# A change to a kernel

A Trainium2 kernel in raw Bass. Each change is traced through the code before it is run; then its result is given, and at the end why.

## The inputs

From the reference program:

~~~python
D_MODEL = 1024
BATCH = 1
SEQ = 256
DEPTH = 2
N_EVEN = (DEPTH + 1) // 2
N_ODD = DEPTH // 2
POOL_WINDOWS = (2, 4, 8, 16)
POOL_GROUPS = 4
POOL_WIDTH = D_MODEL // 2
POOL_GDIM = POOL_WIDTH // POOL_GROUPS
SGU_GROUPS = 4
SGU_WIDTH = D_MODEL // 2
SGU_GDIM = SGU_WIDTH // SGU_GROUPS
SGU_CHUNK = 128
EVEN_IN = POOL_WIDTH + 2 * SGU_WIDTH
EVEN_MIX = POOL_WIDTH + SGU_WIDTH
NSA_HEADS = 8
NSA_KV_GROUPS = 2
NSA_HPG = NSA_HEADS // NSA_KV_GROUPS
NSA_HEAD_DIM = 64
NSA_WIDTH = NSA_HEADS * NSA_HEAD_DIM
NSA_KV_WIDTH = NSA_KV_GROUPS * NSA_HEAD_DIM
CMP_BLOCK = 32
CMP_STRIDE = 16
CMP_HIDDEN = 128
SEL_BLOCK = 64
SEL_TOPK = 16
WINDOW = 512
Q_BLOCK = 128
FORCE_SCORE = 1.0e4
ROPE_THETA = 500000.0
ROPE_DIM = NSA_HEAD_DIM // 4
RET_HEADS = 4
RET_HEAD_DIM = 128
RET_WIDTH = RET_HEADS * RET_HEAD_DIM
RET_CHUNK = 128
RET_THETA = 10000.0
ODD_IN = NSA_WIDTH + 6 * NSA_KV_WIDTH + 3 * NSA_HEADS + 4 * RET_WIDTH
ODD_MIX = NSA_WIDTH + RET_WIDTH
NEG_INF = -1.0e30
N_MOD = 9
def setup_inputs(seed=0):
    out = dict(first_inputs(seed))
    for name, value in second_inputs(seed + 1).items():
        if name != "x":
            out[name + "_2"] = value
    return out
def setup_inputs(seed=0):
    import zlib
    import numpy as np
    out = dict(_drawn_inputs(seed))
    spreads = {}
    factors = {'ev_sgu_ln_g': 2.706,
     'ev_sgu_ln_b': 6.956,
     'od_cmp_k_pos': 8.0,
     'norm_g_2': 4.208,
     'da_subln_2': 8.0,
     'ga_q_norm_2': 8.0,
     'ga_k_norm_2': 8.0}
    for name, (base, spread) in spreads.items():
        noise = np.random.default_rng([zlib.crc32(name.encode()), seed]).standard_normal(out[name].shape)
        drawn = base * np.exp(spread * noise) if base else spread * noise
        out[name] = __import__('jax').numpy.asarray(drawn.astype(out[name].dtype))
    for name, factor in factors.items():
        out[name] = (out[name] * factor).astype(out[name].dtype)
    return out
~~~

## The kernel

This version passes the check below. Parts that the changes do not touch are left out, as marked.

~~~python
from collections import namedtuple
from contextlib import ExitStack
import numpy as np
import concourse.bass as bass
from concourse import mybir
P = 128
D = 1024
KD = D // P
T = 256
T2 = 2 * T
F = 2816
KF = F // P
# ... lines 13 to 15 left out
NADA = 9 * D // 256
NEG = -1.0e30
LAMBDA_INIT = 0.2
GU, DOWN = 2 * 11, 16
def SEG(blocks):
    return blocks, BLK, 2
# ... lines 22 to 29 stand in the diff
def plan():
    loads, done, ada = [0] * SLOTS, 0, 0
    starts = []
    for seg, (blocks, size, tiles) in enumerate(SEGMENTS):
        starts.append(len(SIZES))
        for b in range(blocks):
# ... lines 36 to 41 left out
            ORDER.append(("w", seg, n))
            if b == 1:
                for j in range(FILL.get(seg, 0)):
                    slot = (n + 1 + j % 2) % SLOTS
                    loads[slot] += 1
                    ORDER.append(("ada", ada, slot, loads[slot], len(ADA_SEG) + 1))
                    ADA_SEG[ada] = seg
                    ada += 1
        GEMV_AT[seg] = ada
        ada += GEMV.get(seg, 0)
    return starts
# ... lines 53 to 59 stand in the diff
def lin(table, n, i):
    return table[n] if isinstance(i, int) else i * (table[n + SLOTS] - table[n]) + table[n]
VEC_COLS = {}
_at = 0
for _name, _n in [("mix_pre", 16), ("mix_post", 16), ("ffn_pre", 16), ("ffn_post", 16), ("norm_g", 96),
                  ("pool_scale", 4), ("sgu_g", 4), ("sgu_b", 4), ("gn_g", 4), ("subln", 1), ("q_norm", 1),
                  ("k_norm", 1), ("ada_b", 144), ("c", 16), ("eps6", 1), ("eps5", 1), ("f_nsa", 1),
# ... lines 67 to 73 left out
for _name, _n in [("mask", 128), ("mask_c", 30), ("decay", 4 * 256), ("count", 64)]:
# ... lines 75 to 78 left out
def SEGS():
    n = {"L0": 4, "L1": 8, "L2": 14}.get(STOP)
    return SEGMENTS if n is None else SEGMENTS[:n] + [(2, SEGMENTS[n][1])]
Mark = namedtuple("Mark", "sem n")
def build(nc, A, out):
    fp32, f32r, i32 = mybir.dt.float32, mybir.dt.float32r, mybir.dt.int32
    ACT, ALU, AX = mybir.ActivationFunctionType, mybir.AluOpType, mybir.AxisListType.X
    MUL, ADD, SUB = ALU.mult, ALU.add, ALU.subtract
    ds = bass.ds
    with ExitStack() as ctx:
# ... lines 89 to 100 left out
        ACC = sb("acc", [P, T2])
        DIAG = sb("diag", [P, T2])
        VEC = sb("VEC", [P, NVEC])
        MOD = sb("MOD", [P, 144, 2])
# ... lines 105 to 110 left out
        BANK = [ctx.enter_context(nc.psum_tensor(f"bank{n}", [P, 512], fp32)) for n in range(8)]
# ... lines 112 to 119 left out
        def vec(name, a=0, n=None):
            at, size = VEC_COLS[name]
            return VEC[:, at + a:at + (size if n is None else a + n)]
# ... lines 123 to 140 left out
        def program(pe=None, act=None, dve=None, pool=None, sp=None):
            count = dict.fromkeys(names, 0)
            NV, NS, NT, NG = nc.vector, nc.scalar, nc.tensor, nc.gpsimd
            def up(name, n=1):
                count[name] += n
                return Mark(sems[name], count[name])
            def now(name):
                return Mark(sems[name], count[name])
            held_acc = [None]
            split = [0]
            def run(eng, blocks, unit, body, head=0):
                n, end = split[0], split[0] + blocks
                for _ in range(head):
                    body(0, n)
                    n += unit
                steps = (end - n - 2) // SLOTS
                if steps >= 2:
                    with eng.Fori(0, steps) as i:
                        for j in range(0, SLOTS, unit):
                            body(i, n + j)
                    n += SLOTS * steps
                while n < end:
                    body(0, n)
                    n += unit
            def load_weights():
                holds = [None] * SLOTS
                def load(slot, src, size, n_sem, n_count, dst_i=None):
                    if n_sem is not None:
                        sp.wait_ge(sems[n_sem], n_count)
                    sp.dma_start(RAW[slot][:, 0:size], src).then_inc(sems[f"w_in{slot}"], 16)
                stop = {"L0": 4, "L1": 8, "L2": 14}.get(STOP)
                n8 = nd = 0
                for seg, (blocks, size, tiles) in enumerate(SEGMENTS):
                    if stop is not None and seg > stop:
                        break
                    base = STARTS[seg]
                    src, at = (A["w_main"], n8) if size == BLK else (A["w_down"], nd)
                    if size == BLK:
                        n8 += blocks
                    else:
                        nd += blocks
                    def one(b):
                        slot = (base + b) % SLOTS
                        load(slot, src[at + b], size, *(holds[slot] or (None, 0)))
                        holds[slot] = ("tile_done", DONE[base + b])
                    for b in range(2):
                        one(b)
                    for x in ORDER:
                        if x[0] == "ada" and x[1] in FILLS[seg]:
                            slot = x[2]
                            load(slot, A["w_ada"][x[1]], BLK, *(holds[slot] or (None, 0)))
# ... lines 192 to 199 stand in the diff
                                sp.wait_ge(sems["ada_sum"], i * 32 * gemv + used)
                            src = A["w_ada"][ds(i * 2 * gemv + (GEMV_AT[seg] + gemv * t + h // 2), 1)].rearrange("a p n -> p (a n)")
                            sp.dma_start(HALVES[h % 2][:, :], src[:, h % 2 * (BLK // 2):(h % 2 + 1) * (BLK // 2)])\
# ... lines 203 to 212 stand in the diff
                            for j in range(SLOTS):
                                slot = (base + b + j) % SLOTS
                                sp.wait_ge(sems["tile_done"], lin(DONE, base + b + j - SLOTS, i))
                                sp.dma_start(RAW[slot][:, 0:size],
# ... lines 217 to 230 stand in the diff
                    act.wait_ge(sems[f"w_in{slot}"], lin(ARRIVED, n, i) * 16)
                    NS.activation(WHI[n % 2][:, 0:size], RAW[slot][:, 0:size], ACT.Copy).then_inc(sems["w_hi"], 1)
            def split_lo(i, n):
                if n < NBLK:
                    slot, size = n % SLOTS, SIZES[n]
# ... lines 236 to 274 left out
            def clear_sum(N):
                z = up("dve_step")
# ... lines 277 to 280 left out
            def add_square(i, s0, step, index, k, buf, N):
                first = isinstance(i, int) and not index
# ... lines 283 to 285 left out
                NV.tensor_tensor(YY[:, 0:N], YY[:, 0:N], SQ[buf][:, 0:N], ADD).then_inc(sems["sq_sum"], 1)
# ... lines 287 to 291 left out
                NV.tensor_tensor(GG[:, 0:N], GG[:, 0:N], DIAG[:, 0:N], ADD).then_inc(sems["gg_sum"], 1)
                dve.wait_ge(sems["hg"], i * step + (s0[1] + index + 1))
                NV.tensor_tensor(HG[:, 0:N], HG[:, 0:N], TMP[0][:, 0:N], ADD).then_inc(sems["hg_sum"], 1)
            def put_out(i, s0, step, index, dst, bank, buf, N, gains, k=None):
# ... lines 296 to 298 left out
                first = isinstance(i, int) and not index
# ... lines 300 to 312 left out
            def linear(blocks, N, dst, ready=(None,), gains=None, after=None, base=None):
                (n0, e0), s0 = base or here(), (count["sq"], count["sq_sum"], count["evac"])
                squares = gains is not None
                zero = clear_sum(N) if squares else None
                def at(i, n, per=2):
                    return 2 * (n - n0)
                if on(pe, None if ready[0] else after):
                    def body(i, n):
                        if n == n0 + 1 and isinstance(i, int) and ready[0] is not None:
                            return
                        pe.wait_ge(sems["w_lo"], lin(range(1, NBLK + 1), n, i))
                        banks = [BANK[2 * ((n - n0) % 2) + m] for m in range(2)]
                        if n - n0 >= 2:
                            pe.wait_ge(sems["evac"], i * 8 + (e0 + at(i, n) - 2))
                        if n == n0 and isinstance(i, int) and ready[0] is not None:
                            return first_blocks(N, n, ready, after)
                        for m in range(2):
                            three(banks[m], N, n, HN, m * P, KD, 2 * P).then_inc(sems["tile_done"], 1)
                    run(pe, blocks, 1, body, head=0 if base else 2)
                if on(act, now("gain") if squares and count["gain"] else None):
                    def body(i, n):
                        for m in range(2):
                            t = at(i, n) + m
                            act.wait_ge(sems["tile_done"], i * 8 + (DONE[n] - 1 + m))
                            put_out(i, s0, 8, t, dst[:, ds(i * 8 + t, 1), 0:N], BANK[2 * ((n - n0) % 2) + m], m, N, gains, t)
                        split_hi(i, n + 2)
                    run(act, blocks, 1, body, head=0 if base else 2)
                if on(dve, zero):
                    def body(i, n):
                        if squares:
                            for m in range(2):
                                add_square(i, s0, 8, at(i, n) + m, at(i, n) + m, m, N)
                        split_lo(i, n + 2)
                    run(dve, blocks, 1, body, head=0 if base else 2)
                split[0] += blocks
                for x in SUMS if squares else ():
                    up(x, 2 * blocks)
                return up("evac", 2 * blocks)
            def gemv_half(i, t, h, gemv, base):
                acc, dst = (t * gemv + h // 2) % 2, (ACC, DIAG)
                dve.wait_ge(sems[f"half_in{h % 2}"], i * 16 * 2 * gemv + 16 * (base + gemv * t + h // 2 + 1))
                if h % 2 == 0:
                    need = base + gemv * t + h // 2 - 1
                    if need > 0:
                        dve.wait_ge(sems["ada_red"], i * 2 * gemv + need)
                for k in range(4):
                    for s in range(2):
                        at = 16 * (base + gemv * t) + 8 * h + 2 * k + s
                        if at > 1:
                            dve.wait_ge(sems["ada_sum"], i * 32 * gemv + at - 1)
                        out, w, c = dst[acc][:, s * T:(s + 1) * T], HALVES[h % 2][:, k * T:(k + 1) * T], C[:, 4 * (h % 2) + k, s:s + 1]
                        if k == 0 and h % 2 == 0:
                            op = NV.tensor_scalar(out, w, c, None, MUL)
                        else:
                            op = NV.scalar_tensor_tensor(out, w, c, out, MUL, ADD)
                        op.then_inc(sems["ada_sum"], 1)
            def gemv_reduce(i, t, gemv, base):
                for a in range(gemv):
                    b = gemv * t + a
                    pe.wait_ge(sems["ada_sum"], i * 32 * gemv + 16 * (base + b + 1))
                    for m in range(2):
                        for s in range(2):
                            mm = NT.matmul(BANK[7][:, ds(i * 8 * gemv + (4 * b + 2 * m + s), 1)],
                                           (ACC, DIAG)[b % 2][:, s * T + m * P:s * T + (m + 1) * P], ones[:, 0:1],
                                           start=True, stop=True)
                    mm.then_inc(sems["ada_red"], 1)
            def adaln_gain(L, j, which, mods):
                at = (6 * L + 3 * which + j) * 2 * KD
                row, n = 3 * j + 1 + which, 2 * j + which
                mod = MOD[:, 72 * L + 8 * row:72 * L + 8 * row + 8, :]
                g = vec("norm_g", (6 * L + n) * KD, KD).unsqueeze(2).to_broadcast([P, KD, 2])
                done = up("gain")
                if on(dve, mods):
# ... lines 386 to 394 stand in the diff
                if planned and sp:
                    sp.wait_ge(*now("hn_hi"))
                    next(loader, None)
                if pe:
                    def body(i, n):
                        if n == n0:
# ... lines 401 to 416 stand in the diff
                            act.wait_ge(sems["tile_done"], i * 8 + (DONE[n] - 1 + m))
                            act.wait_ge(sems["g_lo"], i * 4 + (l0 + n - n0))
                            NS.activation(TMP[m][:, 0:N], BANK[m][:, 0:N], ACT.Silu).then_inc(sems["gate_read"], 1)
                        split_hi(i, n + 2)
                        act.wait_ge(sems["tile_done"], lin(DONE, n + 1, i))
                        split_hi(i, n + 3)
                        for m in range(2):
                            act.wait_ge(sems["up_done"], i * 4 + (u0 + n - n0 + m + 1))
                            NS.activation(G[0][:, ds(i * 4 + (n - n0 + m), 1), 0:N], TMP[m][:, 0:N], ACT.Copy)\
                                .then_inc(sems["g_hi"], 1)
# ... lines 427 to 438 stand in the diff
                            NV.tensor_tensor(TMP[m][:, 0:N], TMP[m][:, 0:N], BANK[2 + m][:, 0:N], MUL)\
                                .then_inc(sems["up_done"], 1)
                        split_lo(i, n + 3)
                        for m in range(2):
                            dve.wait_ge(sems["g_hi"], i * 4 + (h0 + n - n0 + m + 1))
                            kt = ds(i * 4 + (n - n0 + m), 1)
                            NV.tensor_tensor(G[1][:, kt, 0:N], TMP[m][:, 0:N], G[0][:, kt, 0:N].bitcast(fp32), SUB)\
                                .then_inc(sems["g_lo"], 1)
                    run(dve, GU, 2, body, head=1)
                split[0] += GU
                for x in ("gate_read", "up_done", "g_hi"):
# ... lines 450 to 467 stand in the diff
                    pe.wait_ge(*now("gate_read"))
                    pe.wait_ge(hidden.sem, hidden.n - 2)
                    def body(i, n):
                        m = (n - n1) // 2
                        if m >= 2 or not isinstance(i, int):
# ... lines 473 to 478 left out
                    run(pe, DOWN, 2, body, head=1)
                if on(act, hidden, now("gain") if count["gain"] else None):
                    NS.activation(SMALL[:, 47:48], vec("eps6"), ACT.Sqrt)
                    def body(i, n):
# ... lines 483 to 488 left out
                    run(act, DOWN, 2, body, head=1)
                if on(dve, zero):
                    def body(i, n):
# ... lines 492 to 495 left out
                    run(dve, DOWN, 2, body, head=1)
# ... lines 497 to 500 left out
            def on(eng, *marks):
                if eng is None:
                    return False
                for m in marks:
                    if m is not None:
                        eng.wait_ge(*m)
                return True
            def bcast(ap, *shape):
                return ap.to_broadcast([P, *shape])
            filling = {}
            def fill_begin(seg, bank, *free):
                filling.update(blocks=FILLS[seg], at=0, bank=BANK[bank], free=free)
            def fill(products):
                for _ in range(products):
                    block, tile, k = filling["at"] // 16, filling["at"] // 8, filling["at"] % 8
                    if block >= len(filling["blocks"]):
                        return
                    if pe:
                        slot, loads = ADA_AT[filling["blocks"][block]]
                        if filling["at"] == 0:
                            for m in (*filling["free"], silu_c):
                                if m is not None:
                                    pe.wait_ge(*m)
                        if filling["at"] % 16 == 0:
                            pe.wait_ge(sems[f"w_in{slot}"], 16 * loads)
                        col = k * 2 * P + (tile % 2) * P
                        mm = NT.matmul(filling["bank"][:, 2 * tile:2 * tile + 2], RAW[slot][:, col:col + P], C[:, k, :],
                                       start=k == 0, stop=k == KD - 1)
                        if filling["at"] % 16 == 15:
                            mm.then_inc(sems["ada_used"], 1)
                    filling["at"] += 1
            def fill_end():
# ... lines 533 to 537 left out
                tiles = slice(2 * filling["blocks"][0], 2 * filling["blocks"][0] + 2 * n)
                kept = up("ada_out")
                if on(dve, done):
                    NV.tensor_tensor(MOD[:, tiles, :], filling["bank"][:, 0:4 * n].rearrange("p (a s) -> p a s", s=2),
                                     vec("ada_b")[:, tiles].unsqueeze(2).to_broadcast([P, 2 * n, 2]), ADD).then_inc(kept.sem, 1)
                return kept
            def inverse_root(N, total, sums, at, *ready):
                c = N // P
                root, inv = up("root"), up("rstd")
                if on(act, total, *ready):
                    NS.activation(SMALL[:, at:at + c], sums, ACT.Sqrt, bias=vec("eps6"), scale=1.0 / D).then_inc(root.sem, 1)
# ... lines 549 to 568 left out
            def square_sum(c0, N, *ready):
# ... lines 570 to 584 left out
                total, kept = up("total", KD), up("dve_step")
                if on(dve, total):
                    NV.tensor_copy(SMALL[:, HH + c0 // P:HH + (c0 + N) // P], BANK[4][:, 0:N // P]).then_inc(kept.sem, 1)
                return kept
            def norms(N, post, n_pre, pre, ready, seg):
                fill_begin(seg, 7, *ready) if seg is not None else filling.update(blocks=[], at=0)
                if pe and count["ada_out"]:
                    pe.wait_ge(*now("ada_out"))
                if dve and count["gain"]:
                    dve.wait_ge(*now("gain"))
                known = ready[-1]
                if post:
# ... lines 597 to 605 left out
                    if pre:
# ... lines 607 to 609 left out
                        if on(dve, total):
# ... lines 611 to 613 left out
                            NV.scalar_tensor_tensor(hh, t1, 2.0, hh, MUL, ADD).then_inc(a3.sem, 1)
# ... lines 615 to 617 left out
                            NV.tensor_tensor(hh, hh, t2, ADD).then_inc(a5.sem, 1)
# ... lines 619 to 636 left out
                kept = fill_end()
                c0, r0, n0, h0, l0 = (count[x] for x in ("scaled", "resid", "normed", "hn_hi", "hn_lo"))
                if on(dve, *ready):
                    if post:
                        dve.wait_ge(*rs_y)
                    for j in range(KD + 4):
# ... lines 643 to 647 left out
                        if post and 0 <= k < KD:
                            dve.wait_ge(sems["scaled"], c0 + k + 1)
                            NV.tensor_tensor(H[:, k, 0:N], H[:, k, 0:N], TMP[k % 2][:, 0:N], ADD).then_inc(sems["resid"], 1)
# ... lines 651 to 660 left out
                        if k >= 0:
                            dve.wait_ge(sems["hn_hi"], h0 + k + 1)
# ... lines 663 to 669 left out
                if act:
                    for k in range(KD):
                        act.wait_ge(sems["normed"], n0 + k + 1)
# ... lines 673 to 677 left out
                        op.then_inc(sems["hn_hi"], 1)
# ... lines 679 to 683 left out
                return [[Mark(sems["hn_hi"], h0 + k + 1) for k in range(KD)],
                        [Mark(sems["hn_lo"], l0 + k + 1) for k in range(KD)], kept]
# ... lines 686 to 693 left out
            def rope(tiles, rot, cos, sin, *ready, banks=(4, 5, 6, 7)):
                free = [None] * len(banks)
                for j, t in enumerate(tiles):
                    b = j % len(banks)
                    bank = BANK[banks[b]]
                    turned = up("pe_step")
                    if on(pe, free[b], *ready):
                        NT.matmul(bank[:, 0:T], rot, t, start=True, stop=True).then_inc(turned.sem, 1)
                    part = up("dve_step")
                    if on(dve, turned):
                        NV.tensor_tensor(TMP[j % 2][:, 0:T], bank[:, 0:T], sin, MUL).then_inc(part.sem, 1)
                    free[b] = part
                    straight = up("dve_step")
                    if on(dve):
                        NV.tensor_tensor(t, t, cos, MUL).then_inc(straight.sem, 1)
                    done = up("dve_step")
                    if on(dve, straight):
                        NV.tensor_tensor(t, t, TMP[j % 2][:, 0:T], ADD).then_inc(done.sem, 1)
                return done
            def tile_norm(items, gain, factor, ready, eps=vec("eps6"), banks=(5, 6)):
# ... lines 714 to 734 left out
                def diagonal(j):
# ... lines 736 to 741 left out
                    if on(pe, diag, dones[b]):
                        NT.matmul(BANK[banks[b]][:, 0:N], ones, SQ[b][:, 0:N], start=True, stop=True).then_inc(spread.sem, 1)
                    spreads[b] = spread
                diagonal(0)
                for j in range(len(items) + 1):
                    if j + 1 < len(items):
                        diagonal(j + 1)
                    if j < len(items):
                        src, N, k = items[j]
                        done = up("dve_step")
                        if on(dve, spreads[j % 2]):
                            NV.scalar_tensor_tensor(src, src, gain(j), BANK[banks[j % 2]][:, 0:N], MUL, MUL).then_inc(done.sem, 1)
# ... lines 754 to 766 left out
            def by_token(src, dst, ready, free=None, banks=(4, 5)):
                last, marks = [free] * len(banks), []
                def step(g):
# ... lines 770 to 776 left out
                    kept = up("act_step")
                    if on(act, turned):
                        NS.activation(dst[:, j:j + n, :].rearrange("p a q -> p (a q)"), BANK[banks[b]][:, 0:n * P], ACT.Copy).then_inc(kept.sem, 1)
# ... lines 780 to 788 left out
            if act:
                act.dma_start(VEC[:, :], A["vec"]).then_inc(in_vec.sem, 16)
                act.dma_start(H[:, :, 0:T], A["x0"][:, :, 0:T]).then_inc(in_h.sem, 16)
                act.dma_start(H[:, :, T:T2], A["x0"][:, :, T:T2]).then_inc(in_ctx.sem, 16)
            loader = load_weights() if sp else None
# ... lines 794 to 797 left out
            if on(act, in_vec):
                NS.activation(SMALL[:, 48:64], vec("c"), ACT.Silu).then_inc(silu_c.sem, 1)
# ... lines 800 to 808 left out
            def pre(L, j, seqs=2):
                return [(T * s, T, lambda k, s=s: column(GA, ((L * 6 + j) * KD) * 2 + s, 2, k), lambda k, s=s: MOD[:, 72 * L + 24 * j + k, s:s + 1])
                        for s in range(seqs)]
            def post(L, j, seqs=2):
                return [(T * s, T, lambda k, s=s: column(GA, ((L * 6 + 3 + j) * KD) * 2 + s, 2, k), None) for s in range(seqs)]
            piece = carve()
            Z = piece(12, T)
# ... lines 816 to 819 left out
            VT = piece(8, P)
# ... lines 821 to 828 left out
            z = linear(6, T, Z, x, after=x[2])
# ... lines 830 to 832 left out
            if on(pool, in_tab):
                NG.affine_select(out=SGUW, in_=SGUW, compare_op=ALU.is_ge, fill=0.0, base=0,
# ... lines 835 to 839 left out
            for g in range(4):
                a = Z[:, g, :]
                src, w = a, 1
                for level in range(g + 1):
                    dst = (W1, W2)[level % 2]
                    s1, s2 = up("dve_step"), up("dve_step")
                    if on(dve, last):
                        NV.tensor_copy(dst[:, 0:w], src[:, 0:w]).then_inc(s1.sem, 1)
                        NV.tensor_tensor(dst[:, w:T], src[:, w:T], src[:, 0:T - w], ADD).then_inc(s2.sem, 1)
                    src, w, last = dst, 2 * w, s2
                d1, d2, d3 = up("dve_step"), up("dve_step"), up("dve_step")
                if on(dve, last):
                    NV.scalar_tensor_tensor(DIFF[:, g, w:T], src[:, w:T], 1.0 / w, a[:, w:T], MUL, SUB).then_inc(d1.sem, 1)
                    dve.wait_ge(*in_tab)
                    NV.tensor_tensor(DIFF[:, g, 0:w], src[:, 0:w], COUNT[:, g, 0:w], MUL).then_inc(d2.sem, 1)
# ... lines 855 to 861 stand in the diff
                scaled = up("act_step")
                if on(act, pooled):
                    NS.activation(DIFF[:, g, :], BANK[g][:, 0:T], ACT.Copy, scale=vec("pool_scale", g, 1)).then_inc(scaled.sem, 1)
                mixed = keep_split(DIFF[:, g, :], g, slice(0, T), scaled)
            V = Z[:, 8:12, :]
            def feature_sum(src, b, m0):
                s1, s2, s3, tot = up("dve_step"), up("dve_step"), up("dve_step"), up("pe_step")
                if on(dve, m0):
                    NV.tensor_tensor(W1, src[:, 0, :], src[:, 1, :], ADD).then_inc(s1.sem, 1)
                    NV.tensor_tensor(W2, src[:, 2, :], src[:, 3, :], ADD).then_inc(s2.sem, 1)
                    dve.wait_ge(*s2)
                    NV.tensor_tensor(W1, W1, W2, ADD).then_inc(s3.sem, 1)
# ... lines 874 to 876 left out
            fill(8)
            tot = feature_sum(V, 4, act_uv)
            fill(16)
# ... lines 880 to 882 left out
            cen = up("dve_step")
            if on(dve, mu):
                NV.tensor_tensor(V, V, DIAG[:, 0:T].unsqueeze(1).to_broadcast([P, 4, T]), SUB).then_inc(cen.sem, 1)
# ... lines 886 to 889 left out
            fill(24)
            root = up("act_step")
            if on(act, tot):
                NS.activation(DIAG[:, 0:T], BANK[5][:, 0:T], ACT.Sqrt, bias=vec("eps5"), scale=1.0 / 512).then_inc(root.sem, 1)
            inv = up("dve_step")
            if on(dve, root):
                NV.reciprocal(DIAG[:, 0:T], DIAG[:, 0:T]).then_inc(inv.sem, 1)
            nrm = up("dve_step")
            if on(dve, inv):
                NV.tensor_tensor(V, V, DIAG[:, 0:T].unsqueeze(1).to_broadcast([P, 4, T]), MUL).then_inc(nrm.sem, 1)
            aff = up("dve_step")
            if on(dve, nrm):
                for g in range(4):
                    op = NV.tensor_scalar(Z[:, 8 + g, :], Z[:, 8 + g, :], vec("sgu_g", g, 1), vec("sgu_b", g, 1), MUL, ADD)
                op.then_inc(aff.sem, 1)
            vt = all_by_token([Z[:, 8 + g, c * P:(c + 1) * P] for g in range(4) for c in range(2)], VT, aff)
            for g in range(4):
                mm_done = up("pe_step")
                if on(pe, vt, sguw, mixed):
# ... lines 909 to 912 left out
                if on(dve, mm_done):
                    NV.tensor_tensor(DIFF[:, g, :].rearrange("p (c t) -> p c t", c=2), BANK[g][:, 0:T].rearrange("p (c t) -> p c t", c=2),
                                     SGUB[:, g, :].unsqueeze(1).to_broadcast([P, 2, P]), ADD).then_inc(b1.sem, 1)
# ... lines 916 to 927 left out
            Z = piece(28, T)
# ... lines 929 to 935 left out
            COSN, SINN, COSR, SINR = (piece(T) for _ in range(4))
# ... lines 937 to 947 left out
            first = here()
            z1 = linear(5, T, Z, x, after=x[2])
# ... lines 950 to 953 left out
            for f, cos, sin in (("f_nsa", COSN, SINN), ("f_ret", COSR, SINR)):
                m = [up("dve_step") for _ in range(11)]
                if on(dve, posf):
# ... lines 957 to 961 left out
                    NV.tensor_scalar(ang, ACC[:, 0:T], vec(f), None, MUL).then_inc(m[0].sem, 1)
                    dve.wait_ge(*m[0])
                    NV.tensor_scalar(q, ang, 1.0 / (2 * np.pi), 12582912.0, MUL, ADD).then_inc(m[1].sem, 1)
                    dve.wait_ge(*m[1])
                    NV.tensor_scalar(q, q, -12582912.0, None, ADD).then_inc(m[2].sem, 1)
                    for j, c in enumerate((C1, C2, C3)):
                        dve.wait_ge(*m[2 + j])
                        NV.scalar_tensor_tensor(ang, q, -c, ang, MUL, ADD).then_inc(m[3 + j].sem, 1)
                    dve.wait_ge(*m[5])
                    NV.tensor_scalar(sin, ang, PI, -PI, ALU.min, ALU.max).then_inc(m[6].sem, 1)
                    NV.tensor_scalar(cos, ang, 0.5 * np.pi, None, ADD).then_inc(m[7].sem, 1)
# ... lines 973 to 975 left out
                    NV.tensor_tensor(cos, cos, q, ADD).then_inc(m[9].sem, 1)
# ... lines 977 to 988 left out
            ROT = (vec("rot_nsa"), COSN, SINN)
            roped = rope([Z[:, t, :] for t in (4, 6, 8)], *ROT, z1, vtok, banks=(5, 6, 7))
            z2 = linear(2, T, Z, base=first)
            roped = rope([Z[:, t, :] for t in range(4)], *ROT, z1, roped)
# ... lines 993 to 1018 left out
            ROT = (vec("rot_ret"), COSR, SINR)
            z3 = linear(1, T, Z, base=first)
            roped = rope([Z[:, t, :] for t in range(10, 14)], *ROT, z2, roped, ge)
            blk = blocks_of(1, hid)
            z4 = linear(2, T, Z, base=first)
            hid, ge = hidden_of(1, blk, roped)
            roped = rope([Z[:, t, :] for t in range(14, 18)], *ROT, z3, roped, ge)
# ... lines 1026 to 1045 left out
            if on(dve, th):
                NV.tensor_scalar(GT, GT, 0.5, 0.5, MUL, ADD).then_inc(sg.sem, 1)
# ... lines 1048 to 1062 left out
            for it in range(len(units) + 3):
# ... lines 1064 to 1072 left out
                if 0 <= w < len(units):
                    j, qt, hf, n, h64 = parts(w)
                    b, head = w % 3, j + 4 * hf
                    m1, m2, m3 = up("dve_step"), up("dve_step"), up("dve_step")
                    if on(dve, probs[w], gates):
                        NV.reciprocal(small(S_CO, w), small(S_SUM, w)).then_inc(m1.sem, 1)
                        dve.wait_ge(*m1)
                        NV.tensor_tensor(small(S_CO, w), small(S_CO, w), GT[:, qt, 3 * head:3 * head + 3], MUL).then_inc(m2.sem, 1)
# ... lines 1081 to 1086 left out
                if u < len(units):
# ... lines 1088 to 1090 left out
                    if on(dve, sc, trans.get(u - 3)):
                        NV.scalar_tensor_tensor(PC[b], BANK[2][:, 0:15], 0.125, MASKC[:, qt, :], MUL, ADD).then_inc(m1.sem, 1)
                        NV.scalar_tensor_tensor(PB[b][:, :, 0:n], BANK[u % 2][:, :].rearrange("p (a n) -> p a n", a=2)[:, :, 0:n], 0.125,
                                                MASK[:, 2 * P - n:2 * P].unsqueeze(1).to_broadcast([P, 2, n]), MUL, ADD).then_inc(m2.sem, 1)
# ... lines 1095 to 1169 left out
            for hh in range(2):
# ... lines 1171 to 1175 left out
                if on(dve, tot):
                    NV.scalar_tensor_tensor(o2, BANK[4 + hh][:, :], -1.0 / P, o2, MUL, ADD).then_inc(cen.sem, 1)
# ... lines 1178 to 1189 left out
            def attend(unit_list, scale, V, PB, PT, neg_lam, ready, fills=0):
                exps, mult, trans, copied, pv, kept = {}, {}, {}, {}, {}, {}
# ... lines 1192 to 1195 left out
                for it in range(last + 3):
# ... lines 1197 to 1233 left out
                    if 0 <= x1 < last:
# ... lines 1235 to 1237 left out
                        if on(act, exps[x1], trans.get(x1 - 3)):
# ... lines 1239 to 1242 left out
                    if 0 <= w < last:
# ... lines 1244 to 1246 left out
                        if on(pe, mult[w], copied.get(w - 2)):
# ... lines 1248 to 1250 left out
                        if on(act, tr, pv.get(w - 2)):
                            NS.activation(PT[b][:, 0:nk], BANK[4 + b][:, 0:nk], ACT.Copy).then_inc(cp.sem, 1)
                        trans[w], copied[w] = tr, cp
                    fill(fills)
                    if r >= 0:
# ... lines 1256 to 1258 left out
                        if on(pe, copied[r], kept.get(r - 1)):
# ... lines 1260 to 1265 left out
                        pv[r], kept[r] = o, ke
# ... lines 1267 to 1269 left out
            Z = piece(24, T2)
            VTK = piece(32, P)
            PB = [piece(2, T2) for _ in range(3)]
            PT = [piece(T2) for _ in range(2)]
            CS = piece(2, T)
            LAM = piece(4, 64)
            in_tab = up("in_tab", 32)
            if on(act, y):
                act.dma_start(CS, A["tab_da"]).then_inc(in_tab.sem, 16)
                act.dma_start(LAM, A["da_lambda"]).then_inc(in_tab.sem, 16)
# ... lines 1280 to 1302 stand in the diff
                NV.tensor_tensor(LAM[:, 0, :], LAM[:, 0, :], LAM[:, 1, :], MUL).then_inc(l1.sem, 1)
                NV.tensor_tensor(LAM[:, 2, :], LAM[:, 2, :], LAM[:, 3, :], MUL).then_inc(l2.sem, 1)
                dve.wait_ge(*l2)
                NV.tensor_reduce(LP[:, 0:1], LAM[:, 0, :], AX, ADD)
                NV.tensor_reduce(LP[:, 1:2], LAM[:, 2, :], AX, ADD).then_inc(l3.sem, 1)
# ... lines 1308 to 1310 left out
            l4, l5 = up("dve_step"), up("dve_step")
            if on(dve, le):
                NV.tensor_tensor(LP[:, 4:5], LP[:, 3:4], LP[:, 2:3], SUB).then_inc(l4.sem, 1)
                dve.wait_ge(*l4)
                NV.tensor_scalar(LP[:, 5:6], LP[:, 4:5], -LAMBDA_INIT, None, ADD).then_inc(l5.sem, 1)
            both = (slice(0, 64), slice(64, P))
            units = [(Z[:, h, :], Z[:, 8 + h, :], h, qt * P, 0 if qt < 2 else T, both, h) for h in range(8) for qt in range(4)]
            o = attend(units, 0.125, lambda c, h: VTK[:, 16 * (h // 4) + 4 * c + h % 4, :], PB, PT, LP[:, 5:6], [roped, vt, l5])
            x = tile_norm([(Y[:, h, :], T2, h) for h in range(8)], lambda h: vec("subln"), 1.0 - LAMBDA_INIT, [o])
            y = linear(4, T2, Y, x, post(0, 1))
# ... lines 1321 to 1323 left out
            if STOP == "L2":
                return finish(sp, [now("resid")])
            y = ffn(T2, post(1, 0), x, None, 14)
            piece = carve()
            Z = piece(12, T2)
            VTK = piece(8, P)
            PB = [piece(2, T2) for _ in range(3)]
            PT = [piece(T2) for _ in range(2)]
            CS = piece(2, T)
# ... lines 1333 to 1336 left out
            first = here()
            z1 = linear(2, T2, Z, x)
            linear(1, T, Z, base=first)
            vt = all_by_token([Z[:, 2 + g, c * P:(c + 1) * P] for c in range(4) for g in range(2)], VTK, z1)
            z = linear(3, T, Z, base=first)
            nqk = tile_norm([(Z[:, t, :], T2, None) for t in (0, 1)] + [(Z[:, t, 0:T], T, None) for t in range(4, 12)],
                            lambda j: vec("k_norm" if j < 2 else "q_norm"), None, [z, vt])
            if dve:
                dve.wait_ge(*in_tab)
            roped = rope([Z[:, t, 0:T] for t in (0, 1, *range(4, 12))], vec("rot_ax"), CS[:, 0, :], CS[:, 1, :], nqk)
# ... lines 1347 to 1357 left out
        def finish(sp, res):
            if sp:
                for m in res:
                    sp.wait_ge(*m)
                sp.dma_start(out, H[:, :, 0:T]).then_inc(sems["stored"], 16)
                sp.wait_ge(sems["stored"], 16)
# ... lines 1364 to 1404 left out
def tables():
# ... lines 1406 to 1416 left out
    count = np.stack([1.0 / np.minimum(np.arange(16) + 1, 2 ** (g + 1)) for g in range(4)]).reshape(1, 64)
# ... lines 1418 to 1422 left out
    return dict(mask=mask, mask_c=np.ascontiguousarray(mask_c), row_ok=row_ok, decay=decay,
                count=np.tile(count, (P, 1)).astype(f32), f_nsa=f_nsa[:, None], f_ret=np.tile(inv, 2)[:, None])
def kernel(**inputs):
    import concourse.bacc as bacc
    from concourse.bass_utils import run_bass_kernel_spmd
    I = {k: np.asarray(v) for k, v in inputs.items()}
# ... lines 1429 to 1446 left out
    parts = dict(
# ... lines 1448 to 1451 left out
        ada_b=by_feature(I["ada_b_2"]),
# ... lines 1453 to 1480 left out
~~~

## The check

Each version is built for the chip and then run in the instruction-level simulator with its race detector on. The run must end, and the outputs must be finite and agree with the reference within bounds. A version can fail by a data race, a semaphore race, a deadlock, NaN or inf, wrong values, a read of memory that it has not written, or a refusal by the build. The simulator fills memory that was never written with NaN and refuses most reads of bytes that still belong to an earlier tile.

## Change 1, to the kernel above

~~~diff
--- before.py
+++ after.py
@@ -22,8 +22,8 @@
 FFN = [SEG(GU), (DOWN, DBLK, 1)]
 SEGMENTS = ([SEG(6), SEG(4)] + FFN + [SEG(14), SEG(4)] + FFN + FFN + [SEG(12), SEG(4)] + FFN
             + FFN + [SEG(6), SEG(4)] + FFN)
-FILL = {0: 2, 1: 8}
-GEMV, PER_PAIR = {8: 22, 12: 20, 14: 20}, 2
+FILL = {0: 2, 1: 6}
+GEMV, PER_PAIR = {8: 20, 10: 4, 12: 20, 14: 20}, {8: 2, 10: 1, 12: 2, 14: 2}
 assert sum(FILL.values()) + sum(GEMV.values()) == 2 * NADA
 SLOTS = 4
 SIZES, DONE, ARRIVED, ORDER, ADA_SEG, GEMV_AT = [], [], [], [], {}, {}
@@ -53,7 +53,7 @@
 STARTS = plan()
 NBLK = len(SIZES)
 GEMVS = {seg: sum(n for k, n in GEMV.items() if k < seg) for seg in GEMV}
-GAINS_AFTER = {8: [(0, 0, 1), (0, 1, 0), (0, 1, 1), (0, 2, 0)], 12: [(0, 2, 1), (1, 0, 0)],
+GAINS_AFTER = {8: [(0, 0, 1), (0, 1, 0)], 10: [(0, 1, 1), (0, 2, 0)], 12: [(0, 2, 1), (1, 0, 0)],
                14: [(1, 0, 1), (1, 1, 0), (1, 1, 1), (1, 2, 0), (1, 2, 1)]}
 FILLS = {seg: [x[1] for x in ORDER if x[0] == "ada" and ADA_SEG[x[1]] == seg] for seg in range(len(SEGMENTS))}
 ADA_AT = {x[1]: (x[2], x[3]) for x in ORDER if x[0] == "ada"}
@@ -192,8 +192,10 @@
                             holds[slot] = ("ada_used", x[4])
                     if stop is not None and seg == stop:
                         break
-                    gemv, planned = PER_PAIR, GEMV.get(seg, 0)
+                    gemv, planned = PER_PAIR.get(seg, 0), GEMV.get(seg, 0)
                     def halves(i, t):
+                        if t < 0:
+                            return
                         for h in range(2 * gemv if t * gemv < planned else 0):
                             used = 8 * (2 * (GEMVS[seg] + gemv * t) + h - 1)
                             if used > 0:
@@ -203,10 +205,10 @@
                                 .then_inc(sems[f"half_in{h % 2}"], 16)
                     for b in range(2, 6 if blocks > 4 else 4):
                         one(b)
-                        if planned and b == 3:
+                        if planned and b == 5:
                             yield
                         if b % 2:
-                            halves(0, b // 2 - 1)
+                            halves(0, b // 2 - 2)
                     b, steps = 6, (blocks - 6) // SLOTS
                     if steps >= 2:
                         with sp.Fori(0, steps) as i:
@@ -217,14 +219,16 @@
                                              src[ds(i * SLOTS + (at + b + j), 1)].rearrange("a p n -> p (a n)"))\
                                     .then_inc(sems[f"w_in{slot}"], 16)
                                 if j % 2:
-                                    halves(i, (b + j) // 2 - 1)
+                                    halves(i, (b + j) // 2 - 2)
                         b += SLOTS * steps
                         for j in range(SLOTS):
                             holds[(base + b - SLOTS + j) % SLOTS] = ("tile_done", DONE[base + b - SLOTS + j])
                     while b < blocks:
                         one(b)
+                        if b % 2:
+                            halves(0, b // 2 - 2)
                         b += 1
-                    halves(0, blocks // 2 - 1)
+                    halves(0, blocks // 2 - 2)
             def split_hi(i, n):
                 if n < NBLK:
                     slot, size = n % SLOTS, SIZES[n]
@@ -386,9 +390,19 @@
                     NV.scalar_tensor_tensor(GA[:, at:at + 2 * KD].rearrange("p (k s) -> p k s", s=2), mod, (0.5, 1.0, 0.5)[j] if which else 1.0, g,
                                             MUL if which else ADD, MUL).then_inc(done.sem, 1)
                 return done
+            def gemv_keep(seg):
+                blocks, first = GEMV[seg], 2 * GEMV_AT[seg]
+                up("ada_sum", 16 * blocks)
+                reduced, kept = up("ada_red", blocks), up("ada_out")
+                if on(dve, reduced):
+                    NV.tensor_tensor(MOD[:, first:first + 2 * blocks, :], BANK[7][:, 0:4 * blocks].rearrange("p (a s) -> p a s", s=2),
+                                     vec("ada_b")[:, first:first + 2 * blocks].unsqueeze(2).to_broadcast([P, 2 * blocks, 2]), ADD)\
+                        .then_inc(kept.sem, 1)
+                for L, j, which in GAINS_AFTER[seg]:
+                    adaln_gain(L, j, which, kept)
             SUMS = ("sq", "sq_sum", "gg", "gg_sum", "hg", "hg_sum")
             def ffn(N, gains, ready, after=None, seg=None):
-                gemv, planned = PER_PAIR, GEMV.get(seg, 0)
+                gemv, planned = PER_PAIR.get(seg, 0), GEMV.get(seg, 0)
                 n0 = split[0]
                 g0, u0, h0, l0 = (count[x] for x in ("gate_read", "up_done", "g_hi", "g_lo"))
                 base = count["ada_red"]
@@ -401,16 +415,16 @@
                             pe.wait_ge(sems["w_lo"], n + 1)
                             return first_blocks(N, n, ready, after)
                         for s in range(2):
-                            if s == 0 and n > n0 and (n - n0 - 2) // 2 * gemv < planned:
-                                gemv_reduce(i, (n - n0) // 2 - 1, gemv, base)
+                            if s == 0 and n > n0 + 2 and planned:
+                                gemv_reduce(i, (n - n0) // 2 - 2, gemv, base)
                             pe.wait_ge(sems["w_lo"], lin(range(1, NBLK + 1), n + s, i))
                             if n > n0:
                                 pe.wait_ge(sems["up_done" if s else "gate_read"], i * 4 + ((u0 if s else g0) + n - n0))
                             for m in range(2):
                                 three(BANK[2 * s + m], N, n + s, HN, m * P, KD, 2 * P).then_inc(sems["tile_done"], 1)
-                    run(pe, GU, 2, body, head=1)
-                    if (GU // 2 - 1) * gemv < planned:
-                        gemv_reduce(0, GU // 2 - 1, gemv, base)
+                    run(pe, GU, 2, body, head=2)
+                    if planned:
+                        gemv_reduce(0, GU // 2 - 2, gemv, base)
                 if act:
                     def body(i, n):
                         for m in range(2):
@@ -427,12 +441,12 @@
                     run(act, GU, 2, body, head=1)
                 if dve:
                     def body(i, n):
-                        halves = 2 * gemv if (n - n0) // 2 * gemv < planned else 0
+                        halves = 2 * gemv if n > n0 else 0
                         for h in range(halves // 2):
-                            gemv_half(i, (n - n0) // 2, h, gemv, base)
+                            gemv_half(i, (n - n0) // 2 - 1, h, gemv, base)
                         split_lo(i, n + 2)
                         for h in range(halves // 2, halves):
-                            gemv_half(i, (n - n0) // 2, h, gemv, base)
+                            gemv_half(i, (n - n0) // 2 - 1, h, gemv, base)
                         for m in range(2):
                             dve.wait_ge(sems["gate_read"], i * 4 + (g0 + n - n0 + m + 1))
                             dve.wait_ge(sems["tile_done"], i * 8 + (DONE[n + 1] - 1 + m))
@@ -450,18 +464,9 @@
                     up(x, KF)
                 hidden = up("g_lo", KF)
                 if planned:
-                    blocks = planned
-                    up("ada_sum", 16 * blocks)
-                    reduced, kept, halves_done = up("ada_red", blocks), up("ada_out"), now("ada_sum")
-                    first = 2 * GEMV_AT[seg]
-                    if on(dve, reduced):
-                        NV.tensor_tensor(MOD[:, first:first + 2 * blocks, :], BANK[7][:, 0:4 * blocks].rearrange("p (a s) -> p a s", s=2),
-                                         vec("ada_b")[:, first:first + 2 * blocks].unsqueeze(2).to_broadcast([P, 2 * blocks, 2]), ADD)\
-                            .then_inc(kept.sem, 1)
-                    for L, j, which in GAINS_AFTER[seg]:
-                        kept = adaln_gain(L, j, which, kept)
+                    gemv_keep(seg)
                     if act:
-                        act.wait_ge(*halves_done)
+                        act.wait_ge(*now("ada_sum"))
                 n1, e1, s0 = split[0], count["evac"], (count["sq"], count["sq_sum"], count["evac"])
                 zero = clear_sum(N)
                 if pe:
@@ -855,7 +860,7 @@
                     dve.wait_ge(*d2)
                     NV.tensor_tensor(DIFF[:, g, 0:w], DIFF[:, g, 0:w], a[:, 0:w], SUB).then_inc(d3.sem, 1)
                 last = d3
-                fill((0, 8, 12, 20)[g])
+                fill((4, 8, 10, 10)[g])
                 pooled = up("pe_step")
                 if on(pe, d3, in_tab):
                     NT.matmul(BANK[g][:, 0:T], POOLW[:, g, :], DIFF[:, g, :], start=True, stop=True).then_inc(pooled.sem, 1)
@@ -1280,23 +1285,42 @@
             x = norms(T2, post(0, 0), T2, pre(0, 1), [y], 10)
             first = here()
             ROT = (vec("rot_ax"), CS[:, 0, :], CS[:, 1, :])
+            ada0 = count["ada_red"]
+            if sp:
+                sp.wait_ge(*now("hn_hi"))
+                next(loader, None)
+            def ada_block(t):
+                if dve and t < 4:
+                    gemv_half(0, t, 0, 1, ada0)
+                    gemv_half(0, t, 1, 1, ada0)
+                if pe and t:
+                    gemv_reduce(0, t - 1, 1, ada0)
             z1 = linear(4, T2, Z, x, after=x[2])
             linear(1, T2, Z, base=first)
             if dve:
                 dve.wait_ge(*in_tab)
-            roped = rope([Z[:, t, 0:T] for t in range(4)], *ROT, z1)
+            roped = rope([Z[:, t, 0:T] for t in range(4)], *ROT, z1, banks=(4, 5, 6))
+            ada_block(0)
             z2 = linear(1, T2, Z, base=first)
-            roped = rope([Z[:, t, 0:T] for t in range(4, 8)], *ROT, z1, roped)
-            z3 = linear(2, T2, Z, base=first)
-            roped = rope([Z[:, t, 0:T] for t in range(8, 12)], *ROT, z2, roped)
+            roped = rope([Z[:, t, 0:T] for t in range(4, 8)], *ROT, z1, roped, banks=(4, 5, 6))
+            z3 = linear(1, T2, Z, base=first)
+            ada_block(1)
+            z3 = linear(1, T2, Z, base=first)
+            roped = rope([Z[:, t, 0:T] for t in range(8, 12)], *ROT, z2, roped, banks=(4, 5, 6))
             linear(1, T2, Z, base=first)
-            roped = rope([Z[:, t, 0:T] for t in range(12, 16)], *ROT, z3, roped)
-            z4 = linear(2, T2, Z, base=first)
+            ada_block(2)
+            z4 = linear(1, T2, Z, base=first)
+            roped = rope([Z[:, t, 0:T] for t in range(12, 16)], *ROT, z3, roped, banks=(4, 5, 6))
+            z4 = linear(1, T2, Z, base=first)
+            ada_block(3)
             z = linear(1, T2, Z, base=first)
+            ada_block(4)
+            gemv_keep(10)
+            roped = now("dve_step")
             vt = roped
             for f in range(2):
                 vt = all_by_token([Z[:, 16 + 4 * f + h, c * P:(c + 1) * P] for c in range(4) for h in range(4)],
-                                  VTK[:, 16 * f:16 * f + 16, :], (z4, z)[f], vt, (4, 5, 6, 7))
+                                  VTK[:, 16 * f:16 * f + 16, :], (z4, z)[f], vt, (4, 5, 6))
             l1, l2, l3 = up("dve_step"), up("dve_step"), up("dve_step")
             LP = SMALL[:, 16:24]
             if on(dve, in_tab, z):
~~~

### Trace

1. The diff, in order.
 - FILL[1] goes 8→6, GEMV[8] 22→20, a new GEMV[10]=4, and PER_PAIR becomes a dict.
 - GAINS_AFTER moves (0,1,1) and (0,2,0) to segment 10.
 - Loader: `gemv` is per segment, the yield moves to b==5, and `halves` runs one pair later (`b // 2 - 2`), also in the tail.
 - `gemv_keep` is new: MOD, BANK[7], ada_red, ada_out, gain.
 - ffn: PE and DVE shift by one pair, PE uses head=2.
 - The even mixer's fill counts become 4, 8, 10, 10.
 - Segment 10: `ada_block`, a split of the linears, rope and by_token without bank 7.

2. Totals. NADA = 9*1024//256 = 36, so 2*NADA = 72. FILL sum 8, GEMV sum 20+4+20+20 = 64, total 72. The assert holds. Segments: 0 SEG6, 1 SEG4, 2-3 FFN, 4 SEG14, 5 SEG4, 6-7, 8-9 FFN, 10 SEG12, 11 SEG4, 12-13, 14-15 FFN. GEMV_AT: 8→8, 10→28, 12→32, 14→52, ending at 72. GEMVS: 8→0, 10→20, 12→24, 14→44.

3. Gains against blocks: each block gives two MOD tiles. After fill, tiles 0..15; after 8, to 55; after 10, to 63; after 12, to 103; after 14, to 143. `adaln_gain` reads row 8*(3j+1+which)+72L. (0,0,1): row 2, tiles 16-23. (0,1,0): row 4, 32-39. (0,1,1): row 5, 40-47; (0,2,0): row 7, 56-63, ready after 10. (0,2,1): row 8, 64-71; (1,0,0): 72+8=80-87, within 103. MOD shift rows for pre(0,1): rows 24-31, ready. Segment 8 supplies up to 55, covering row 5, 40-47. Is GA for (0,1,1) used before segment 10's end? It is post(0,1), used after segment 11's linear. `pre(0,1)` at the norms before segment 10 uses (0,1,0), kept in 8. pre(0,2) needs (0,2,0) and shift row 6, tiles 48-55: ready. Each use meets its data.

4. The fills in the even mixer. FILLS[1] has 6 blocks, 96 products. ORDER places ada after b==1, slots (n+1), (n+2) alternating, 3 each. Printed fill calls: 4+8+10+10 = 32, then 8+16+24 = 48, giving 80; omitted calls may add more and `fill_end` is left out. FILLS[0] has two blocks, 32 products. Before the change the sum was 0+8+12+20 = 40, plus 48 = 88 against 128 for 8 blocks, so at least 40 came from unseen places. Now 80 printed plus 40 is 120 ≥ 96; `fill` returns past the end. If the unseen calls include a `fill_end` that drains, that closes too. Which segment `fill_begin` is active is in left-out lines, but the allowance points the safe way.

5. Loader for a 22-block ffn segment, gemv 2, planned 20. b=2..5: b=3 calls halves(0,-1), which returns; b=5 yields and then halves(0,0). steps=(22-6)//4=4. Loop j=1: (6+1)//2-2=1; j=3: 2; with i each adds 2 pairs, i*2*gemv = 4 blocks per trip. Trips give t=1..8. b=22; the tail while is empty; final halves(0,11-2=9). t=0..9, 10 pairs, 20 blocks. In loop, the guard t*gemv<planned at t=1,2 is true. The final call uses i=0, t=9, base correct. The DVE consumes t=(n-n0)//2-1 for n>n0: t=0..9. Agreement in count.

6. DVE `run(dve, GU, 2, body, head=1)`: head n0; then steps=(22-2-2)//4=4, loop over n0+2, n0+4 (t=0,1) with i up to 3 giving t to 7; then n=n0+18: t=8; n0+20: t=9. In the loop `isinstance(i,int)` matters not for halves. `need = base + gemv*t + h//2 - 1 > 0` at t=0: base for segment 8 is 0, need=-1 in trip 0, so no wait is emitted in any trip. At t=0,h=0 in the loop, i=1 the required wait would be ada_red ≥ 4-1=3. Without it ACC is overwritten in trip 1 before the PE has read block 2 (ACC at t=1,h=0)? The question: is it protected? For h=2 (block 1), need=0, also no wait, in trip 1 needing 4. Formerly head=1 put t=0 in the head and the loop started at t=1 (need 1>0), so the wait was emitted. Now base=0 for segment 8 only.

7. Is base really 0 there? `base = count["ada_red"]`; `ada_red` is raised only in `gemv_keep` and previously in ffn. Fill uses ada_used. Segment 8 is the first GEMV, so base=0. The same holds for `at > 1` in ada_sum: at t=0, `at`=0 and 1 for the first two, so those waits are skipped in every trip; s=0,k=0 overwrite ACC.

8. Other orderings for trip 1. DVE block 4 (ACC) at t=0,i=1 overwrites block 2 data (ACC from t=1, i=0). PE reads block 2 in `gemv_reduce(i,t=1)`. PE body: head=2 covers n0, n0+2; loop starts at n0+4 with reduce t=(4)//2-2=0, then n0+6 with t=1. So block 2 and 3 are reduced at the start of pair n0+6. DVE block 4 is computed at pair n=n0+6 (i=1, j=0), before its waits on gate_read and tile_done of that pair. DVE at the end of pair n0+4 waited g_hi for that pair, which comes from ACT after up_done; tile_done for n0+5 was waited on. That shows PE finished the n0+4 pair's matmuls, but not the reduce at n0+6, issued after them. So nothing orders PE's reads of ACC with the DVE write.

9. Can another wait close it? The half_in wait for block 4: the loader issues halves when `ada_sum ≥ i*32*gemv + used`, a DVE count, not PE. RAW slots wait on tile_done at n0+6+... : the SP queue is in order, and in its loop the waits for `DONE[base+b+j-SLOTS]`. Block 4 is loader t=4 linear: loop t index 1,2 | 3,4 with trips, so t=2 (pair index) holds blocks 4,5: loader trip 0, j=3, after waiting DONE for block base+6+3-4 = base+5. That is tile_done of n0+5, still before the reduce at n0+6. The reduce does precede w_lo for n0+6; split_lo of n0+6 was done by DVE in pair n0+4. PE reduce waits ada_sum ≥ 16*(2+1)=48, satisfied at the end of DVE pair n0+4's half work. The PE reads then sit behind pair n0+4's six-fold products; DVE after tile_done of n0+5 still does the multiply, waits ACT and split, so in time PE usually goes first, but no semaphore orders it.

10. Could the omitted lines hold more? `gemv_half` and `gemv_reduce` are printed whole, and so are DVE's body waits. The g_lo, gate_read and up_done waits bind PE to DVE, not the reverse past the reduce. The Trainium skill states engines synchronise only through semaphores. Straight-line trips t=8,9 (n0+18, +20) do emit waits with i=0: need=0+16-1=15, good.

11. Also the ada_sum wait at at≤1: trip 1's first DVE write over ACC follows earlier DVE accumulations into DIAG and ACC; later waits of trip 0 and g_hi chains cover those. Segment 10: gemv_half with i=0, base 20 gives need>0; hence waits are emitted. Bank 7 is dropped from rope and by_token there, and linear uses banks 0-3. The `STOP` branches themselves are untouched by the diff. Segment 12 and 14 have base 24 and 44, so only segment 8 shows the gap.

12. Weighing: the segment 8 loop loses the ada_red wait on blocks 4i and 4i+1, leaving DVE's write of ACC and DIAG unordered with PE's read of blocks 4i-2 and 4i-1. The forecast is a data race on ACC, flagged by the detector independent of timing; wrong values are less likely since PE tends to finish first.

Verdict before the run: it fails with a data race (chance of passing: 12 in 100).

### Result

The version failed with a data race.

~~~text
RaceCondition: Single-core race (core 0)
WRITE(acc) without proper synchronization with prior op READ(acc) which is PE instruction #5327, but this WRITE is only synchronized with PE instructions through #5326.
Prior Instruction I-14563 :  PE Matmult out=[dt.float32@bank7_set:R[PE_tmp_14561][[512, 128], [1, 1]]] in=[dt.float32@VEC_set+473:[[985, 128], [1, 1]], dt.float32@acc_set:[[512, 128], [1, 128]]] start_tensor_calc=True stop_tensor_calc=True tile_size=(128, 128) tile_position=(0, 0) 
Current Instruction I-6201 : DVE TensorScalarPtr wait:S[half_in0]>=R[DVE_tmp_6198] out=[dt.float32@acc_set:[[512, 128], [1, 256]]] in=[dt.float32@half0_set:[[1024, 128], [1, 256]], dt.float32@SMALL_set+48:[[64, 128], [1, 1]]] op0=AluOpType.mult reverse0=False op1=AluOpType.bypass reverse1=False apply_transpose=False is_tensor_scalar_addr=False is_scalar_tensor_tensor=False is_tensor_tensor_scan=False negate_second_output=False  update:S[ada_sum]++1
~~~

## Trying a fix

Step 6 found it: I-6201, the DVE multiply into acc, waits on half_in0 but not ada_red, so PE #5327, I-14563, the acc read into bank7, stays unordered. Pair t=0 must leave the DVE loop, whose first pair then has need=1; head=2 does that and restores both guards.

~~~diff
--- before.py
+++ after.py
@@ -459,5 +459,5 @@
                             NV.tensor_tensor(G[1][:, kt, 0:N], TMP[m][:, 0:N], G[0][:, kt, 0:N].bitcast(fp32), SUB)\
                                 .then_inc(sems["g_lo"], 1)
-                    run(dve, GU, 2, body, head=1)
+                    run(dve, GU, 2, body, head=2)
                 split[0] += GU
                 for x in ("gate_read", "up_done", "g_hi"):
~~~

With n0 and n0+2 in the head, the DVE loop starts at t=1, emits both ada_red waits in each of four trips, and leaves only n0+20. Its blocks stay inside the segment, and PE reduces t=0 before it needs anything of that pair, so no deadlock appears. The risks are left-out lines of split_lo and a hidden conflict over HALVES, ACC or DIAG in segment 10. Chance of passing: 77 in 100.

The patched version passed the check.

The run confirms that `head=2` closes the race and that no second fault shows in the simulator; the patched version was not run on a chip. It cures the fault: the waits on `ada_red` that the schedule needs are now emitted, and the shift by one pair stays whole. The DVE loop keeps four trips of two pairs: one straight-line pair moves from behind the loop to in front of it. The guard `if need > 0` is still a build-time test, and no other printed place needs mending.

## Why change 1 failed

The rule that decides the case is from the Trainium skill's architecture page: engines synchronise only through semaphores, and unsynchronised access to the same memory is a real hazard. A wait dropped when the code is built is missing on every trip.

The kernel before the change used `head=1` with t=0 at n0, so its loop began at t=1 and emitted the waits. A chip can be harmed, depending on timing; not run.

The trace in hindsight. The forecast was right, by the right cause. Steps 6 and 8 decided it.

Step 3, post(0,1) "used after segment 11's linear": it is handed to that `linear` itself, whose ACT part waits on `gain` before its first block. The gain is made in segment 10, so the step's conclusion holds.

Step 9, "Block 4 is loader t=4 linear": it is pair t=2, as the same sentence then says. Step 9, 48 "satisfied at the end of DVE pair n0+4's half work": h=0 and h=1 reach 48 before `split_lo`; the end gives 64. Step 9's "six-fold products" is a guess, since `three` is not printed. Step 10, "so are DVE's body waits": `split_lo`, called there, is partly left out. Its "gate_read" does not bind PE to DVE directly: ACT raises `gate_read`, and both PE and DVE wait on it.

Step 12 also calls the write of `DIAG` unordered. It passes over the `split_lo` between h=1 and h=2: ACT likely makes that call's `WHI` block only after `tile_done` of n0+6, which PE raises after the reduce, so that write likely follows PE's read.

Step 4's "at least 40 came from unseen places" rested on left-out lines. The failing run settles that no unseen wait orders the `ACC` pair, and the patched version's pass shows that its fills suffice.

To carry over. When a change shifts a software pipeline by a stage, recount which stage index the rolled loop starts at on each engine, and check every wait guarded by a build-time test such as `need > 0` for the later trips.
